# A change to a kernel

A Trainium2 kernel in Tile for eight cores. Each change is traced through the code before it is run; then its result is given, and at the end why.

## The inputs

From the reference program:

~~~python
D_MODEL = 1024
BATCH = 1
SEQ = 512
DEPTH = 2
N_MIXERS = 2
EPS = 1e-6
BLOCK = 128
RET_HEADS = D_MODEL // 256
RET_DK = 256
RET_DV = 2 * RET_DK
RET_QK = RET_HEADS * RET_DK
RET_V = RET_HEADS * RET_DV
RET_IN = 2 * RET_QK + 2 * RET_V
ROPE_BASE = 10000.0
SB_HEADS = D_MODEL // 64
SB_DH = 64
SB_IN = 3 * SB_HEADS * SB_DH
D_FF = 2816
CONV_W = 3
kernel_name = "hybrid_retention_stickbreaking_convffn"
_drawn_inputs = setup_float32
def setup_float32(seed: int = 0) -> dict:
    key = jax.random.key(0)
    ks = jax.random.split(key, 16)
    n_ret = (DEPTH + 1) // 2
    n_sb = DEPTH // 2
    nrm = lambda k, shape, fan_in: jax.random.normal(k, shape, jnp.float32) * fan_in ** -0.5
    gain = lambda k, shape: 1.0 + 0.02 * jax.random.normal(k, shape, jnp.float32)
    return {
        "x": jax.random.normal(ks[0], (BATCH, SEQ, D_MODEL), jnp.float32),
        "ret_norm": gain(ks[1], (n_ret, D_MODEL)),
        "ret_w_in": nrm(ks[2], (n_ret, D_MODEL, RET_IN), D_MODEL),
        "ret_w_out": nrm(ks[3], (n_ret, RET_V, D_MODEL), RET_V),
        "sb_norm": gain(ks[4], (n_sb, D_MODEL)),
        "sb_w_in": nrm(ks[5], (n_sb, D_MODEL, SB_IN), D_MODEL),
        "sb_w_out": nrm(ks[6], (n_sb, SB_HEADS * SB_DH, D_MODEL), SB_HEADS * SB_DH),
        "ffn_norm": gain(ks[7], (DEPTH, D_MODEL)),
        "ffn_w_up": nrm(ks[8], (DEPTH, D_MODEL, 2 * D_FF), D_MODEL),
        "ffn_conv_w": nrm(ks[9], (DEPTH, CONV_W, 2 * D_FF), CONV_W),
        "ffn_conv_b": 0.02 * jax.random.normal(ks[10], (DEPTH, 2 * D_FF), jnp.float32),
        "ffn_w_down": nrm(ks[11], (DEPTH, D_FF, D_MODEL), D_FF),
        "final_norm": gain(ks[12], (D_MODEL,)),
    }
def setup_float32(seed=0):
    import zlib
    import numpy as np
    out = dict(_drawn_inputs(seed))
    spreads = {}
    factors = {'sb_norm': 5.093, 'ffn_norm': 3.006, 'ffn_conv_b': 3.062, 'final_norm': 2.89}
    for name, (base, spread) in spreads.items():
        noise = np.random.default_rng([zlib.crc32(name.encode()), seed]).standard_normal(out[name].shape)
        drawn = base * np.exp(spread * noise) if base else spread * noise
        out[name] = __import__('jax').numpy.asarray(drawn.astype(out[name].dtype))
    for name, factor in factors.items():
        out[name] = (out[name] * factor).astype(out[name].dtype)
    return out
def setup_inputs():
    return {k: jnp.asarray(v).astype(jnp.bfloat16) for k, v in setup_float32(0).items()}
~~~

## The kernel

This version passes the check below.

~~~python
import ml_dtypes
import numpy as np
import concourse.bass as bass
from concourse import mybir
A = mybir.ActivationFunctionType
O = mybir.AluOpType
AX = mybir.AxisListType
F32 = mybir.dt.float32
B16 = mybir.dt.bfloat16
RANKS = ("core_a", "core_b", "hbm")
EPS = 1e-6
T = 256
E = 2
FT = (128, 128, 96)
def input_shard_spec():
    return {
        "x": (None, None, RANKS),
        "ret_norm": (None, RANKS),
        "sb_norm": (None, RANKS),
        "ffn_norm": (None, RANKS),
        "final_norm": (RANKS,),
        "ret_w_out": (None, RANKS, None),
        "sb_w_out": (None, RANKS, None),
        "ffn_w_down": (None, RANKS, None),
    }
def _tables():
    i = np.arange(128)
    ident = (i[:, None] == i[None, :]).astype(np.float32)
    after = -(i[:, None] > i[None, :]).astype(np.float32)
    mask = np.where(i[:, None] >= i[None, :], -1e30, 0.0).astype(np.float32)
    mats = np.concatenate([ident, after, -np.ones((128, 128)), mask, np.ones((128, 128))], 1)
    pos = np.arange(512, dtype=np.float64)
    freq = 10000.0 ** (-np.arange(0, 256, 2, dtype=np.float64) / 256)
    ang = freq[:, None] * pos[None, :]
    j = np.arange(512)
    dec = []
    for h in range(4):
        lg = np.log(1.0 - 2.0 ** (-5.0 - h))
        d = j[None, :] - i[:, None]
        dec.append(np.where(d >= 0, np.exp(np.maximum(d, 0) * lg) / 16.0, 0.0))
    b = lambda a: np.ascontiguousarray(a).astype(ml_dtypes.bfloat16)
    trig = np.concatenate([np.cos(ang), np.sin(ang)], 1)
    return b(mats), trig.astype(np.float32), np.stack(dec).astype(np.float32)
def kernel(tc, ins, outs):
    nc = tc.nc
    V, S, P, G = nc.vector, nc.scalar, nc.tensor, nc.gpsimd
    mats_d, trig_d, dec_d = _tables()
    mats_d = nc.inline_tensor(mats_d, "k_mats")
    trig_d = nc.inline_tensor(trig_d, "k_trig")
    dec_d = nc.inline_tensor(dec_d, "k_dec")
    with (
        tc.sbuf_pool(name="keep", bufs=1) as keep,
        tc.sbuf_pool(name="work", bufs=2) as work,
        tc.psum_pool(name="pmm", bufs=6) as pmm,
        tc.psum_pool(name="psm", bufs=2) as psm,
    ):
        def kt(shape, dt, name):
            return keep.tile(shape, dt, name=name)
        share = {"ab": "p1", "ex": "p2", "ll": "gf", "ob": "av"}
        def wt(shape, dt, name):
            return work.tile(shape, dt, name=name, tag=share.get(name, name))
        def bank(name="mm"):
            return pmm.tile([128, 2, T], F32, name=name, tag="mm")
        def small(shape, name, dt=F32):
            return psm.tile(shape, dt, name=name, tag="sm")
        xin = kt([128, 4, 128], B16, "xin")
        mats = kt([128, 5, 128], B16, "mats")
        xsrc = ins["x"][0].rearrange("(b p) f -> p b f", p=128)
        nc.sync.dma_start(out=xin[:, 0:2], in_=xsrc[:, 0:2])
        nc.scalar.preload_act_table_set("silu_and_others")
        nc.scalar.dma_start(out=mats[:], in_=mats_d[:, :].rearrange("p (m c) -> p m c", m=5))
        nc.sync.dma_start(out=xin[:, 2:4], in_=xsrc[:, 2:4])
        IDN, AFT, NEG, MSK, ONE = (mats[:, i, :] for i in range(5))
        gains = kt([128, 5], B16, "gains")
        gainf = kt([128, 5], F32, "gainf")
        def load_gain(c, after=None):
            g = (ins["ret_norm"][0], ins["ffn_norm"][0], ins["sb_norm"][0], ins["ffn_norm"][1], ins["final_norm"][:])[c]
            d = nc.scalar.dma_start(out=gains[:, c : c + 1], in_=g.rearrange("(p o) -> p o", o=1))
            if after is not None:
                sync_after(d, after)
            G.tensor_copy(gainf[:, c : c + 1], gains[:, c : c + 1])
        load_gain(0)
        pid = nc.sync.partition_id()
        head = nc.sync.snap(pid // 2)
        wr = kt([128, 8, 4, 256], B16, "wr")
        rw = ins["ret_w_in"][0].rearrange("(k p) c -> p k c", p=128)
        def sync_after(load, *others):
            for o in others:
                if o is not None:
                    tc.add_manual_dep(
                        load.ins, o.ins.name,
                        mybir.DependencyInfo(mybir.DependencyClass.Sync, mybir.DependencyReason.DATA),
                        reason="keep the DMA queues clear for the exchanges",
                    )
        def load_wr(j, after=None):
            off = (head * 256, 1024 + head * 256, 2048 + pid * 256, 4096 + pid * 256)[j]
            sync_after(nc.sync.dma_start(out=wr[:, :, j, :], in_=rw[:, :, bass.ds(off, 256)]), after)
        trig = kt([128, 2, 512], F32, "trig")
        dec = kt([128, 512], F32, "dec")
        wro = kt([128, 2, 1024], B16, "wro")
        crow = kt([16, 352], B16, "crow")
        conv = kt([128, 3, 16], F32, "conv")
        wup = [kt([128, 8, 2, 352], B16, f"wup{l}") for l in range(2)]
        wdn = [kt([128, 3, 1024], B16, f"wdn{l}") for l in range(2)]
        wsb = kt([128, 8, 3, 128], B16, "wsb")
        wso = kt([128, 1024], B16, "wso")
        def load(after, out, in_):
            d = nc.sync.dma_start(out=out, in_=in_)
            sync_after(d, after)
        def load_k(after):
            load_wr(1, after)
            load(after, trig[:], trig_d[:, :].rearrange("p (m c) -> p m c", m=2))
            load_wr(2, after)
            load_wr(3, after)
        def load_ret(after):
            for c in range(1, 5):
                load_gain(c, after)
            load(after, dec[:], dec_d[bass.ds(head, 1), :, :].rearrange("o p c -> p (o c)"))
            load(after, wro[:], ins["ret_w_out"][0].rearrange("(k p) c -> p k c", p=128))
            for l in range(2):
                for gv in range(2):
                    r = (l * 2 + gv) * 4
                    off = gv * 2816 + pid * 352
                    load(after, crow[r : r + 3, :], ins["ffn_conv_w"][l][:, bass.ds(off, 352)])
                    load(after, crow[r + 3 : r + 4, :], ins["ffn_conv_b"][l : l + 1, bass.ds(off, 352)])
        def load_up(l, kk, after):
            src = ins["ffn_w_up"][l].rearrange("(k p) c -> p k c", p=128)
            for gv in range(2):
                load(after, wup[l][:, kk, gv, :], src[:, kk, bass.ds(gv * 2816 + pid * 352, 352)])
        def load_down(l, after):
            src = ins["ffn_w_down"][l]
            load(after, wdn[l][:, 0:2, :], src[0:256, :].rearrange("(k p) c -> p k c", p=128))
            load(after, wdn[l][0:96, 2, :], src[256:352, :])
        def load_stick(j, after):
            if j < 3:
                src = ins["sb_w_in"][0].rearrange("(k p) c -> p k c", p=128)
                load(after, wsb[:, :, j, :], src[:, :, bass.ds(j * 1024 + pid * 128, 128)])
            else:
                load(after, wso[:], ins["sb_w_out"][0])
        half = kt([128, 2], F32, "nhalf")
        V.memset(half[:], -0.5)
        N_X = 18
        hs = [kt([128, T + E], B16, f"hs{h}") for h in range(2)]
        hr = [kt([128, 8, T + E], B16, f"hr{h}") for h in range(2)]
        as4 = [kt([128, 8, T + E], B16, f"as{h}") for h in range(2)]
        ar4 = [kt([128, 8, T + E], B16, f"ar{h}") for h in range(2)]
        shared = [t[:] for t in hr + ar4]
        xres = kt([128, 512], F32, "xres")
        qT = kt([128, 2, 512], B16, "qT")
        kT = kt([128, 2, 512], B16, "kT")
        vv = kt([128, 4, 256], B16, "vv")
        sqk = kt([128, 2, 2], F32, "sqk")
        steps = kt([128, 2, 2], F32, "steps")
        usb = [kt([128, 6, T + 2], F32, f"usb{h}") for h in range(2)]
        V.memset(usb[0][:, :, 0:2], 0.0)
        qS = kt([128, 2, 512], B16, "qS")
        G.memset(qS[:], 0.0)
        kS = kt([128, 512], B16, "kS")
        vS = kt([128, 4, 128], B16, "vS")
        with tc.collective(replica_groups=[list(range(8))], shared_outs=shared, sems=N_X) as cc:
            sems = list(cc.sems)
            todo = []
            def then_load(last):
                if todo:
                    for f, *a in todo.pop(0):
                        f(*a, last)
            def gather(dst, src):
                sem = sems.pop()
                inc = cc.remote_dma_broadcast_einops(dst, src, remote_sem=sem, repeat="R p f -> S p R f")
                cc.wait_inc(sem, inc, acquire=[dst])
            def alltoall(dst, src):
                sem = sems.pop()
                inc = cc.remote_dma_broadcast_einops(dst, src, remote_sem=sem, rearrange="R p S f -> S p R f")
                cc.wait_inc(sem, inc, acquire=[dst])
            def norm_scale(s, h):
                x = xres[:, h * T : (h + 1) * T]
                sq = wt([128, T], B16, "sq")
                V.tensor_mul(sq[:], x, x)
                S.activation(hs[h][:, 0:T], x, A.Copy, scale=gainf[:, s : s + 1])
                return sq
            def norm_send(h, sq):
                ps = small([128, 2], "ss")
                for b in range(2):
                    P.matmul(ps[:, b : b + 1], sq[:, b * 128 : (b + 1) * 128], ONE[:, 0:1], start=True, stop=True)
                last = V.tensor_copy(hs[h][:, T : T + 2], ps[:])
                gather(hr[h][:], hs[h][:])
                then_load(last)
            def meansq(h):
                st = wt([128, 2], F32, "st")
                V.tensor_reduce(st[:], hr[h][:, :, T : T + 2].rearrange("p r j -> p j r"), AX.X, O.add)
                V.tensor_scalar(st[:], st[:], 1.0 / 1024, EPS, O.mult, O.add)
                return st
            def rsqrt_of(h):
                st = meansq(h)
                rs = wt([128, 2], F32, "rs")
                G.tensor_tensor(rs[:], st[:], half[:], O.pow)
                return rs
            def spread(rs):
                hl = wt([128, 2, 2], B16, "rhl")
                V.tensor_copy(hl[:, 0, :], rs[:])
                V.tensor_sub(hl[:, 1, :], rs[:], hl[:, 0, :])
                ps = small([128, T], "rsp")
                for b in range(2):
                    for i in range(2):
                        P.matmul(ps[:, b * 128 : (b + 1) * 128], hl[:, i, b : b + 1].to_broadcast([128, 128]), IDN, start=i == 0, stop=i == 1)
                out = wt([128, T], F32, "rsb")
                S.copy(out[:], ps[:])
                return out
            def proj(ps, w, src, n=128):
                for k in range(8):
                    P.matmul(ps, w(k), src[:, k, 0:T], start=k == 0, stop=k == 7)
            def add_reduced(ps, h):
                x = xres[:, h * T : (h + 1) * T]
                V.tensor_add(x, ps, x)
            def retention(h):
                src = hr[h]
                t0 = h * T
                def rope(ps, dst):
                    p1 = wt([128, 2, T], F32, "p1")
                    p2 = wt([128, 2, T], F32, "p2")
                    V.tensor_mul(p1[:], ps[:], trig[:, :, t0 : t0 + T])
                    for m in range(2):
                        V.tensor_mul(p2[:, m, :], ps[:, m, :], trig[:, 1 - m, t0 : t0 + T])
                    V.tensor_sub(dst[:, 0, t0 : t0 + T], p1[:, 0, :], p1[:, 1, :])
                    V.tensor_add(dst[:, 1, t0 : t0 + T], p2[:, 0, :], p2[:, 1, :])
                bq = bank()
                for m in range(2):
                    proj(bq[:, m, :], lambda k: wr[:, k, 0, m * 128 : (m + 1) * 128], src)
                st = meansq(h)
                rs = wt([128, 2], F32, "rs")
                G.tensor_tensor(rs[:], st[:], half[:], O.pow)
                yield "q"
                rope(bq, qT)
                yield "rq"
                bk = bank()
                for m in range(2):
                    proj(bk[:, m, :], lambda k: wr[:, k, 1, m * 128 : (m + 1) * 128], src)
                V.tensor_scalar(steps[:, h, :], st[:], EPS, None, O.mult)
                V.tensor_mul(sqk[:, h, :], rs[:], rs[:])
                yield "k"
                rope(bk, kT)
                yield "rk"
                bv = bank()
                for b in range(2):
                    for k in range(8):
                        P.matmul(bv[:, b, :], src[:, k, b * 128 : (b + 1) * 128], wr[:, k, 2, :], start=k == 0, stop=k == 7)
                S.copy(vv[:, 2 * h : 2 * h + 2, :], bv[:])
                rsb = spread(rs)
                yield "v"
                bg = bank()
                for m in range(2):
                    proj(bg[:, m, :], lambda k: wr[:, k, 3, m * 128 : (m + 1) * 128], src)
                yield "g"
                gs = wt([128, 2, T], F32, "gs")
                gf = wt([128, 2, T], F32, "gf")
                V.tensor_mul(gf[:], bg[:], rsb[:].unsqueeze(1).to_broadcast([128, 2, T]))
                S.activation(gs[:], gf[:], A.Silu)
                yield "gf"
                nb = 2 * h + 2
                sc = wt([128, 4, T], B16, "sc")
                for sb in range(nb):
                    lo = max(sb * 128 - t0, 0)
                    ps = bank("scp")
                    for m in range(2):
                        P.matmul(ps[:, 0, lo:T], kT[:, m, sb * 128 : (sb + 1) * 128], qT[:, m, t0 + lo : t0 + T], start=m == 0, stop=m == 1)
                    off = t0 + lo - sb * 128
                    V.scalar_tensor_tensor(sc[:, sb, lo:T], ps[:, 0, lo:T], sqk[:, sb // 2, sb % 2 : sb % 2 + 1], dec[:, off : off + T - lo], O.mult, O.mult)
                yield "s"
                bo = bank()
                for m in range(2):
                    for sb in range(nb):
                        lo = max(sb * 128 - t0, 0)
                        P.matmul(bo[:, m, lo:T], vv[:, sb, m * 128 : (m + 1) * 128], sc[:, sb, lo:T], start=sb == 0, stop=sb == nb - 1)
                y = wt([128, 2, T], B16, "y")
                V.tensor_mul(y[:], bo[:], gs[:])
                osq = wt([128, 2, T], B16, "osq")
                S.activation(osq[:], bo[:], A.Square)
                yield "o"
                dst = as4[h]
                for b in range(2):
                    for n in range(2):
                        ps = bank()
                        pf = ps[:].rearrange("p a c -> p (a c)")
                        for m in range(2):
                            P.matmul(pf, y[:, m, b * 128 : (b + 1) * 128], wro[:, m, n * 512 : (n + 1) * 512], start=m == 0, stop=m == 1)
                        o = dst[:, n * 4 : n * 4 + 4, b * 128 : (b + 1) * 128]
                        last = (S.copy if n or h == 0 else V.tensor_copy)(o, pf.rearrange("p (d c) -> p d c", d=4))
                    if b == 0:
                        pss = small([128, 2], "oss")
                        for c in range(2):
                            for m in range(2):
                                P.matmul(pss[:, c : c + 1], osq[:, m, c * 128 : (c + 1) * 128], ONE[:, 0:1], start=m == 0, stop=m == 1)
                        V.tensor_copy(dst[:, :, T : T + 2], pss[:].unsqueeze(1).to_broadcast([128, 8, 2]))
                alltoall(ar4[h][:], dst[:])
                then_load(last)
                yield "end"
            def ret_reduce(h):
                rv = ar4[h]
                st = wt([128, 4, 2], F32, "st4")
                V.tensor_add(st[:], rv[:, 0:8:2, T : T + 2], rv[:, 1:8:2, T : T + 2])
                V.scalar_tensor_tensor(st[:], st[:], 1.0 / 512, steps[:, h : h + 1, :].to_broadcast([128, 4, 2]), O.mult, O.add)
                rs = wt([128, 4, 2], F32, "rs4")
                for b in range(2):
                    G.tensor_tensor(rs[:, :, b], st[:, :, b], half[:, 0:1].to_broadcast([128, 4]), O.pow)
                yield "p"
                dg = wt([128, 2, 4, 128], B16, "dg4")
                for b in range(2):
                    for hd in range(4):
                        V.tensor_scalar(dg[:, b, hd, :], IDN, rs[:, hd, b : b + 1], None, O.mult)
                yield "d"
                ps = bank()
                for b in range(2):
                    for r in range(8):
                        P.matmul(ps[:, 0, b * 128 : (b + 1) * 128], rv[:, r, b * 128 : (b + 1) * 128], dg[:, b, r // 2, :], start=r == 0, stop=r == 7)
                add_reduced(ps[:, 0, :], h)
                sq = norm_scale(1, h)
                yield "r"
                norm_send(h, sq)
                yield "end"
            def reduce(s, h):
                ps = bank()
                for r in range(8):
                    P.matmul(ps[:, 0, :], IDN, ar4[h][:, r, 0:T], start=r == 0, stop=r == 7)
                add_reduced(ps[:, 0, :], h)
                sq = norm_scale(s, h)
                yield "r"
                norm_send(h, sq)
                yield "end"
            def taps(m, n, l, gv, j):
                c = (l * 2 + gv) * 4 + j
                return conv[0:n, m, c : c + 1]
            def ffn(l, h):
                src = hr[h]
                u = usb[h]
                rsb = None
                ys = wt([128, 3, T], B16, "ys")
                held = []
                def mul():
                    if held:
                        m, n, sg, c = held.pop()
                        (G if m < 2 else V).tensor_mul(ys[0:n, m, :], sg[0:n], c[0:n])
                for m, n in enumerate(FT):
                    ps = bank()
                    for gv in range(2):
                        proj(ps[0:n, gv, :], lambda k: wup[l][:, k, gv, m * 128 : m * 128 + n], src)
                        if m == 2 and gv == 0:
                            yield "h"
                    yield "m"
                    if rsb is None:
                        rsb = spread(rsqrt_of(h))
                        yield "n"
                    j = slice(2 * m, 2 * m + 2)
                    cs = []
                    for gv in range(2):
                        i = 2 * m + gv
                        V.tensor_mul(u[0:n, i, 2 : 2 + T], ps[0:n, gv, :], rsb[0:n])
                        c0 = wt([128, T], F32, f"c0{gv}")
                        S.activation(c0[0:n], u[0:n, i, 2 : 2 + T], A.Identity, bias=taps(m, n, l, gv, 3), scale=taps(m, n, l, gv, 2))
                        cs.append(c0)
                    mul()
                    if m < 2:
                        t = wt([128, T], F32, "ct")
                        S.activation(t[0:n], u[0:n, 2 * m + 1, 0:T], A.Copy, scale=taps(m, n, l, 1, 0))
                    for d in (1, 2):
                        for gv in range(2):
                            if d == 2 and gv and m < 2:
                                G.tensor_add(cs[1][0:n], cs[1][0:n], t[0:n])
                                continue
                            V.scalar_tensor_tensor(
                                cs[gv][0:n], u[0:n, 2 * m + gv, 2 - d : 2 - d + T], taps(m, n, l, gv, 2 - d), cs[gv][0:n], O.mult, O.add
                            )
                    sg = wt([128, T], F32, "sg")
                    S.activation(sg[0:n], cs[0][0:n], A.Silu)
                    if h == 0:
                        G.tensor_copy(usb[1][0:n, j, 0:2], u[0:n, j, T : T + 2])
                    held.append((m, n, sg, cs[1]))
                    if m < 2:
                        mul()
                    yield "c"
                dst = as4[h]
                pss = [bank() for i in range(4)]
                def down(m, i):
                    n = FT[m]
                    for j in range(2):
                        d = 2 * i + j
                        P.matmul(pss[i][:, j, :], wdn[l][0:n, m, d * 128 : (d + 1) * 128], ys[0:n, m, :], start=m == 0 and j == 0, stop=m == 2 and j == 1)
                for i in range(4):
                    down(0, i)
                mul()
                for i in range(4):
                    down(1, i)
                yield "d"
                mul()
                for i in range(4):
                    down(2, i)
                    last = (V.tensor_copy if i % 2 else S.copy)(dst[:, 2 * i : 2 * i + 2, 0:T], pss[i][:])
                alltoall(ar4[h][:, :, 0:T], dst[:, :, 0:T])
                then_load(last)
                yield "end"
            def stick(h):
                src = hr[h]
                t0 = h * T
                nb = 2 * h + 2
                bqk = bank()
                for j in range(2):
                    proj(bqk[:, j, :], lambda k: wsb[:, k, j, :], src)
                rs = rsqrt_of(h)
                rsb = spread(rs)
                for hd in range(2):
                    hp = slice(hd * 64, hd * 64 + 64)
                    V.scalar_tensor_tensor(qS[hp, hd, t0 : t0 + T], bqk[hp, 0, :], 0.125, rsb[hp], O.mult, O.mult)
                V.tensor_mul(kS[:, t0 : t0 + T], bqk[:, 1, :], rsb[:])
                yield "qk"
                bv = bank()
                for b in range(2):
                    for k in range(8):
                        P.matmul(bv[:, 0, b * 128 : (b + 1) * 128], src[:, k, b * 128 : (b + 1) * 128], wsb[:, k, 2, :], start=k == 0, stop=k == 7)
                for b in range(2):
                    S.activation(vS[:, 2 * h + b, :], bv[:, 0, b * 128 : (b + 1) * 128], A.Copy, scale=rs[:, b : b + 1])
                yield "v"
                los = [max(sb * 128 - t0, 0) for sb in range(nb)]
                sp = wt([128, 4, 2, T], B16, "sp")
                ls = wt([128, 4, 2, T], B16, "ls")
                av = wt([128, 4, 2, T], B16, "av")
                zs = {}
                for sb in reversed(range(nb)):
                    ps = zs[sb] = bank("z")
                    lo = los[sb]
                    diag = sb * 128 >= t0
                    P.matmul(ps[:, :, lo:T], kS[:, sb * 128 : (sb + 1) * 128], qS[:, :, t0 + lo : t0 + T], start=True, stop=not diag)
                    if diag:
                        P.matmul(ps[:, :, lo : lo + 128], IDN, MSK.unsqueeze(1).to_broadcast([128, 2, 128]), start=False, stop=True)
                yield "z"
                lls = {}
                def chain(sb):
                    lo = los[sb]
                    z = zs[sb][:, :, lo:T]
                    ab = wt([128, 2, T], F32, "ab")[:, :, lo:T]
                    ex = wt([128, 2, T], F32, "ex")[:, :, lo:T]
                    ll = lls[sb] = wt([128, 2, T], F32, "ll")[:, :, lo:T]
                    S.activation(ab, z, A.Abs)
                    S.activation(ex, ab, A.Exp, scale=-1.0)
                    S.activation(ll, ex, A.Ln, bias=1.0)
                def soft(sb):
                    lo = los[sb]
                    z = zs[sb][:, :, lo:T]
                    V.scalar_tensor_tensor(sp[:, sb, :, lo:T], z, 0.0, lls[sb], O.max, O.add)
                    V.scalar_tensor_tensor(ls[:, sb, :, lo:T], z, 0.0, lls[sb], O.min, O.subtract)
                def logs(sb):
                    lo = los[sb]
                    ps = bank("la")
                    mm = [(IDN, ls, sb), (AFT, sp, sb)] + [(NEG, sp, j) for j in reversed(range(sb + 1, nb))]
                    for i, (w, r, j) in enumerate(mm):
                        P.matmul(ps[:, :, los[j] : T], w, r[:, j, :, los[j] : T], start=i == 0, stop=i == len(mm) - 1)
                    S.activation(av[:, sb, :, lo:T], ps[:, :, lo:T], A.Exp)
                for sb in reversed(range(nb)):
                    chain(sb)
                    yield "c"
                    soft(sb)
                    yield "f"
                    if sb < nb - 1:
                        logs(sb + 1)
                        yield "l"
                logs(0)
                yield "l"
                oT = wt([128, T], B16, "oT")
                po = psm.tile([64, 2, T], F32, name="po", tag="sm")
                for hd in range(2):
                    for sb in range(nb):
                        lo = los[sb]
                        P.matmul(po[:, hd, lo:T], vS[:, sb, hd * 64 : hd * 64 + 64], av[:, sb, hd, lo:T], start=sb == 0, stop=sb == nb - 1)
                    (S.copy if hd else V.tensor_copy)(oT[hd * 64 : hd * 64 + 64, :], po[:, hd, :])
                yield "o"
                dst = as4[h]
                for i in range(4):
                    ps = bank()
                    for j in range(2):
                        d = 2 * i + j
                        P.matmul(ps[:, j, :], wso[:, d * 128 : (d + 1) * 128], oT[:], start=True, stop=True)
                    last = (S.copy if i % 2 else V.tensor_copy)(dst[:, 2 * i : 2 * i + 2, 0:T], ps[:])
                alltoall(ar4[h][:, :, 0:T], dst[:, :, 0:T])
                then_load(last)
                yield "end"
            def final(h):
                rd = bank()
                for r in range(8):
                    P.matmul(rd[:, 0, :], IDN, ar4[h][:, r, 0:T], start=r == 0, stop=r == 7)
                add_reduced(rd[:, 0, :], h)
                x = xres[:, h * T : (h + 1) * T]
                xg = wt([128, T], B16, "xg")
                S.activation(xg[:], x, A.Copy, scale=gainf[:, 4:5])
                sq = wt([128, T], B16, "sq")
                V.tensor_mul(sq[:], x, x)
                yield "r"
                ps = small([128, 2, 128], "xo", B16)
                for b in range(2):
                    P.transpose(ps[:, b, :], xg[:, b * 128 : (b + 1) * 128], IDN)
                S.copy(hs[h][:, 0:256], ps[:].rearrange("p b f -> p (b f)"))
                norm_send(h, sq)
                yield "t"
                rs = rsqrt_of(h)
                ob = wt([128, 2, 8, 128], B16, "ob")
                for b in range(2):
                    if b:
                        V.tensor_scalar(ob[:, b], hr[h][:, :, b * 128 : (b + 1) * 128], rs[:, b : b + 1], None, O.mult)
                    else:
                        S.activation(ob[:, b], hr[h][:, :, b * 128 : (b + 1) * 128], A.Copy, scale=rs[:, b : b + 1])
                    (nc.sync if b else nc.scalar).dma_start(
                        out=outs[0][0, h * T + b * 128 : h * T + (b + 1) * 128, :],
                        in_=ob[:, b].rearrange("p r f -> p (r f)"),
                    )
                yield "end"
            cold = bank("cold")
            def warm(n):
                for i in range(n):
                    P.matmul(cold[:, 0, :], IDN, mats[:, 0:2, :].rearrange("p a c -> p (a c)"), start=True, stop=True)
            streams = {}
            def go(script):
                for step in script.split():
                    name, to = step.split(".")
                    at = next(streams[name])
                    assert at == to, (step, at)
            todo += [
                [(load_k,)],
                [(load_ret,), (load_up, 0, slice(0, 8))],
                [(load_down, 0)],
                [(load_stick, 0)],
                [(load_stick, 1)],
                [(load_stick, 2)],
                [(load_stick, 3)],
                [(load_up, 1, slice(0, 4))],
                [(load_up, 1, slice(4, 8))],
                [(load_down, 1)],
            ]
            load_wr(0)
            warm(4)
            for h in range(2):
                ps = small([128, T], "xt", B16)
                for b in range(2):
                    P.transpose(ps[:, b * 128 : (b + 1) * 128], xin[:, 2 * h + b, :], IDN)
                V.tensor_copy(xres[:, h * T : (h + 1) * T], ps[:])
                sq = norm_scale(0, h)
                warm(4)
                norm_send(h, sq)
            warm(8)
            order = tc.manual_schedule(engines={mybir.EngineType.PE, mybir.EngineType.Activation, mybir.EngineType.DVE})
            with order:
                streams.update(
                    ra=retention(0), rb=retention(1), x1=ret_reduce(0), y1=ret_reduce(1),
                    fa=ffn(0, 0), fb=ffn(0, 1), x2=reduce(2, 0), y2=reduce(2, 1),
                    sa=stick(0), sb=stick(1), x3=reduce(3, 0), y3=reduce(3, 1),
                    ga=ffn(1, 0), gb=ffn(1, 1), x4=final(0), y4=final(1),
                )
                go("ra.q ra.rq ra.k ra.rk ra.v ra.g ra.gf")
                pc = small([128, 3, 16], "pc", B16)
                for m, n in enumerate(FT):
                    P.transpose(pc[0:n, m, :], crow[:, m * 128 : m * 128 + n], IDN[0:16, 0:16])
                V.tensor_copy(conv[:, 0:2, :], pc[:, 0:2, :])
                V.tensor_copy(conv[0:96, 2, :], pc[0:96, 2, :])
                go("ra.s rb.q ra.o rb.rq rb.k ra.end rb.rk rb.v rb.g x1.p rb.gf x1.d rb.s x1.r rb.o x1.end rb.end")
                go("fa.m fa.n y1.p fa.c y1.d fa.m fa.c fa.h y1.r fa.m y1.end fa.c fa.d")
                go("fb.m fb.n fa.end fb.c fb.m fb.c fb.h x2.r fb.m x2.end fb.c")
                nc.scalar.preload_act_table_set("natural_log_exp_and_others")
                go("fb.d sa.qk fb.end")
                go("sa.v sa.z sa.c sa.f sa.c y2.r y2.end sa.f sa.l sa.l sb.qk sb.v sa.o sb.z sb.c sa.end")
                go("sb.f sb.c sb.f sb.l sb.c sb.f sb.l sb.c x3.r x3.end sb.f sb.l sb.l")
                nc.scalar.preload_act_table_set("silu_and_others")
                go("sb.o sb.end ga.m ga.n ga.c ga.m ga.c ga.h y3.r ga.m y3.end ga.c ga.d")
                go("gb.m gb.n ga.end gb.c gb.m gb.c gb.h x4.r gb.m x4.t gb.c gb.d gb.end x4.end y4.r y4.t y4.end")
~~~

## The check

Each version is built for the chip and then run in the instruction-level simulator with its race detector on. The run must end, and the outputs must be finite and agree with the reference within bounds. A version can fail by a data race, a semaphore race, a deadlock, NaN or inf, wrong values, a read of memory that it has not written, or a refusal by the build. The simulator fills memory that was never written with NaN and refuses most reads of bytes that still belong to an earlier tile. Tile gives a tile its slot at its first write; tiles of one tag take their slots in the order in which the code first writes them, while other ready work may be reordered; a deadlock over slots is found when the kernel is built. The race detector takes semaphore waits and drains, with what follows from them, as order. Queue order serves between TensorE's matmuls and transposes, except in the row-tile case below; on another engine it does not order a compute instruction's write after an earlier compute instruction's read, whatever the distance. It also counts as data races, when nothing orders them, two engines on one PSUM bank and 32-partition quadrant, reads included; two matmuls from different row tiles of one tiling mode into one bank and quadrant; and two Pool instructions in which different Q7 cores both read or both write the same 16 partitions, the cores being counted from each operand's start partition. A wait on an engine's compute instruction covers its earlier compute instructions. Most reads of SBUF or PSUM bytes last written under another tensor's name are refused, padding included.

## Change 1, to the kernel above

~~~diff
--- before.py
+++ after.py
@@ -78,8 +78,8 @@
             d = nc.scalar.dma_start(out=gains[:, c : c + 1], in_=g.rearrange("(p o) -> p o", o=1))
             if after is not None:
                 sync_after(d, after)
-            G.tensor_copy(gainf[:, c : c + 1], gains[:, c : c + 1])
         load_gain(0)
+        G.tensor_copy(gainf[:, 0:1], gains[:, 0:1])
         pid = nc.sync.partition_id()
         head = nc.sync.snap(pid // 2)
         wr = kt([128, 8, 4, 256], B16, "wr")
@@ -182,7 +182,7 @@
                 ps = small([128, 2], "ss")
                 for b in range(2):
                     P.matmul(ps[:, b : b + 1], sq[:, b * 128 : (b + 1) * 128], ONE[:, 0:1], start=True, stop=True)
-                last = V.tensor_copy(hs[h][:, T : T + 2], ps[:])
+                last = S.copy(hs[h][:, T : T + 2], ps[:])
                 gather(hr[h][:], hs[h][:])
                 then_load(last)
             def meansq(h):
@@ -332,51 +332,64 @@
             def ffn(l, h):
                 src = hr[h]
                 u = usb[h]
-                rsb = None
                 ys = wt([128, 3, T], B16, "ys")
-                held = []
-                def mul():
-                    if held:
-                        m, n, sg, c = held.pop()
-                        (G if m < 2 else V).tensor_mul(ys[0:n, m, :], sg[0:n], c[0:n])
-                for m, n in enumerate(FT):
-                    ps = bank()
-                    for gv in range(2):
+                def up(m, gvs, ps):
+                    n = FT[m]
+                    for gv in gvs:
                         proj(ps[0:n, gv, :], lambda k: wup[l][:, k, gv, m * 128 : m * 128 + n], src)
-                        if m == 2 and gv == 0:
-                            yield "h"
-                    yield "m"
-                    if rsb is None:
-                        rsb = spread(rsqrt_of(h))
-                        yield "n"
-                    j = slice(2 * m, 2 * m + 2)
-                    cs = []
+                def evac(m, ps):
+                    n = FT[m]
                     for gv in range(2):
                         i = 2 * m + gv
                         V.tensor_mul(u[0:n, i, 2 : 2 + T], ps[0:n, gv, :], rsb[0:n])
                         c0 = wt([128, T], F32, f"c0{gv}")
                         S.activation(c0[0:n], u[0:n, i, 2 : 2 + T], A.Identity, bias=taps(m, n, l, gv, 3), scale=taps(m, n, l, gv, 2))
                         cs.append(c0)
-                    mul()
-                    if m < 2:
+                    if h == 0:
+                        G.tensor_copy(usb[1][0:n, 2 * m : 2 * m + 2, 0:2], u[0:n, 2 * m : 2 * m + 2, T : T + 2])
+                def conv_glu(m):
+                    n = FT[m]
+                    cg, cv = cs[2 * m : 2 * m + 2]
+                    if m == 0:
                         t = wt([128, T], F32, "ct")
-                        S.activation(t[0:n], u[0:n, 2 * m + 1, 0:T], A.Copy, scale=taps(m, n, l, 1, 0))
+                        S.activation(t[0:n], u[0:n, 1, 0:T], A.Copy, scale=taps(m, n, l, 1, 0))
                     for d in (1, 2):
-                        for gv in range(2):
-                            if d == 2 and gv and m < 2:
-                                G.tensor_add(cs[1][0:n], cs[1][0:n], t[0:n])
+                        for gv, c in ((0, cg), (1, cv)):
+                            if d == 2 and gv and m == 0:
+                                G.tensor_add(c[0:n], c[0:n], t[0:n])
                                 continue
                             V.scalar_tensor_tensor(
-                                cs[gv][0:n], u[0:n, 2 * m + gv, 2 - d : 2 - d + T], taps(m, n, l, gv, 2 - d), cs[gv][0:n], O.mult, O.add
+                                c[0:n], u[0:n, 2 * m + gv, 2 - d : 2 - d + T], taps(m, n, l, gv, 2 - d), c[0:n], O.mult, O.add
                             )
                     sg = wt([128, T], F32, "sg")
-                    S.activation(sg[0:n], cs[0][0:n], A.Silu)
-                    if h == 0:
-                        G.tensor_copy(usb[1][0:n, j, 0:2], u[0:n, j, T : T + 2])
-                    held.append((m, n, sg, cs[1]))
-                    if m < 2:
-                        mul()
-                    yield "c"
+                    S.activation(sg[0:n], cg[0:n], A.Silu)
+                    return lambda: (V if m else G).tensor_mul(ys[0:n, m, :], sg[0:n], cv[0:n])
+                cs = []
+                ps = [bank()]
+                up(0, (0, 1), ps[0])
+                yield "m"
+                rsb = spread(rsqrt_of(h))
+                yield "n"
+                evac(0, ps[0])
+                yield "e"
+                conv_glu(0)()
+                yield "c"
+                ps.append(bank())
+                up(1, (0, 1), ps[1])
+                yield "m"
+                evac(1, ps[1])
+                yield "e"
+                ps.append(bank())
+                up(2, (0,), ps[2])
+                yield "h"
+                up(2, (1,), ps[2])
+                yield "m"
+                conv_glu(1)()
+                yield "c"
+                evac(2, ps[2])
+                yield "e"
+                mul = conv_glu(2)
+                yield "c"
                 dst = as4[h]
                 pss = [bank() for i in range(4)]
                 def down(m, i):
@@ -384,11 +397,9 @@
                     for j in range(2):
                         d = 2 * i + j
                         P.matmul(pss[i][:, j, :], wdn[l][0:n, m, d * 128 : (d + 1) * 128], ys[0:n, m, :], start=m == 0 and j == 0, stop=m == 2 and j == 1)
-                for i in range(4):
-                    down(0, i)
-                mul()
-                for i in range(4):
-                    down(1, i)
+                for m in range(2):
+                    for i in range(4):
+                        down(m, i)
                 yield "d"
                 mul()
                 for i in range(4):
@@ -511,9 +522,11 @@
                     )
                 yield "end"
             cold = bank("cold")
+            still = kt([128, T], B16, "still")
+            V.memset(still[:], 0.0)
             def warm(n):
                 for i in range(n):
-                    P.matmul(cold[:, 0, :], IDN, mats[:, 0:2, :].rearrange("p a c -> p (a c)"), start=True, stop=True)
+                    P.matmul(cold[:, 0, :], still[:, 0:128], still[:], start=True, stop=True)
             streams = {}
             def go(script):
                 for step in script.split():
@@ -533,16 +546,17 @@
                 [(load_down, 1)],
             ]
             load_wr(0)
-            warm(4)
+            warm(12)
             for h in range(2):
                 ps = small([128, T], "xt", B16)
                 for b in range(2):
                     P.transpose(ps[:, b * 128 : (b + 1) * 128], xin[:, 2 * h + b, :], IDN)
                 V.tensor_copy(xres[:, h * T : (h + 1) * T], ps[:])
                 sq = norm_scale(0, h)
-                warm(4)
+                if h == 0:
+                    warm(4)
                 norm_send(h, sq)
-            warm(8)
+            warm(6)
             order = tc.manual_schedule(engines={mybir.EngineType.PE, mybir.EngineType.Activation, mybir.EngineType.DVE})
             with order:
                 streams.update(
@@ -555,15 +569,16 @@
                 pc = small([128, 3, 16], "pc", B16)
                 for m, n in enumerate(FT):
                     P.transpose(pc[0:n, m, :], crow[:, m * 128 : m * 128 + n], IDN[0:16, 0:16])
+                V.tensor_copy(gainf[:, 1:5], gains[:, 1:5])
                 V.tensor_copy(conv[:, 0:2, :], pc[:, 0:2, :])
                 V.tensor_copy(conv[0:96, 2, :], pc[0:96, 2, :])
                 go("ra.s rb.q ra.o rb.rq rb.k ra.end rb.rk rb.v rb.g x1.p rb.gf x1.d rb.s x1.r rb.o x1.end rb.end")
-                go("fa.m fa.n y1.p fa.c y1.d fa.m fa.c fa.h y1.r fa.m y1.end fa.c fa.d")
-                go("fb.m fb.n fa.end fb.c fb.m fb.c fb.h x2.r fb.m x2.end fb.c")
+                go("fa.m fa.n y1.p fa.e fa.c y1.d fa.m fa.e fa.h y1.r fa.m y1.end fa.c fa.e fa.c fa.d")
+                go("fb.m fb.n fa.end fb.e fb.c fb.m fb.e fb.h x2.r fb.m x2.end fb.c fb.e fb.c")
                 nc.scalar.preload_act_table_set("natural_log_exp_and_others")
                 go("fb.d sa.qk fb.end")
                 go("sa.v sa.z sa.c sa.f sa.c y2.r y2.end sa.f sa.l sa.l sb.qk sb.v sa.o sb.z sb.c sa.end")
                 go("sb.f sb.c sb.f sb.l sb.c sb.f sb.l sb.c x3.r x3.end sb.f sb.l sb.l")
                 nc.scalar.preload_act_table_set("silu_and_others")
-                go("sb.o sb.end ga.m ga.n ga.c ga.m ga.c ga.h y3.r ga.m y3.end ga.c ga.d")
-                go("gb.m gb.n ga.end gb.c gb.m gb.c gb.h x4.r gb.m x4.t gb.c gb.d gb.end x4.end y4.r y4.t y4.end")
+                go("sb.o sb.end ga.m ga.n ga.e ga.c ga.m ga.e ga.h y3.r ga.m y3.end ga.c ga.e ga.c ga.d")
+                go("gb.m gb.n ga.end gb.e gb.c gb.m gb.e gb.h x4.r gb.m x4.t gb.c gb.e gb.c gb.d gb.end x4.end y4.r y4.t y4.end")
~~~

### Trace

1. The hunks in order.
- `load_gain`: the Pool copy into `gainf` leaves the helper. Column 0 keeps a Pool copy at the call.
- `norm_send`: the copy of `ss` (PSUM, tag `sm`) into `hs[h][:, T:T+2]` moves from Vector to Scalar, so `last` is a Scalar instruction.
- `ffn`: the loop becomes `up`, `evac`, `conv_glu` and a new yield `e`. Touched: `c00`, `c01`, `ct`, `sg`, `ys`, `usb`, the `mm` banks.
- `down`: products 0 and 1 run in one loop.
- `still` [128,256] bf16 is new and feeds `warm`; the warm counts change.
- `V.tensor_copy(gainf[:, 1:5], gains[:, 1:5])` is new in the ordered block.
- The four scripts of `go` change.

2. Gains: who writes columns 1 to 4 before they are read? `todo` is popped once per exchange. The first `norm_send` pops `load_k`; the second pops `load_ret`, which runs `load_gain(c, after)` for 1 to 4. Both calls are traced before the ordered block, so the four DMAs precede the new Vector copy in the trace, and that copy waits for them by data dependency. The first reader is `norm_scale(1, 0)` in `x1.r`, traced later. Column 4 is read in `final`. The operands are SBUF, bf16 to fp32, 128 partitions, all legal for Vector. Column 0 is written by Pool before `norm_scale(0, 0)`.

3. Does the gain DMA, issued on the Scalar queue, now wait on a Scalar instruction in a way that locks? `last` is `S.copy` of the second `norm_send`; `sync_after(d, after)` makes the DMA follow it. The copy needs the `ss` matmuls, which need `sq` and the mean-column `ONE`. None of these needs the gains in columns 1 to 4. The edge runs from an earlier instruction to a later one, so no cycle forms. The Vector copy then needs only those DMAs.

4. `norm_send` on Scalar: legality and order. The source is fp32 PSUM and the output bf16 in SBUF. The Trainium skill's PSUM page lets ScalarE read PSUM, and restricts narrow dtypes only on writes to PSUM, so the form is legal. `hs[h][:, 0:T]` is also written by Scalar, and `gather(hr[h][:], hs[h][:])` reads both parts through tracked tile accesses. In `final`, `S.copy(hs[h][:, 0:256], ...)` does not overlap columns 256 and 257. Could the in-order Scalar queue block? At `y2.end`, `sa.c` has put Abs, Exp and Ln ahead, which need only `z` and each other. The matmuls for `ss` need `sq`, written in `y2.r`. The copy completes. Copy being present in both preloaded sets is what the Trainium skill's ScalarE page says of cheap functions. Nothing blocks.

5. Do the scripts match the generator? `ffn` yields m, n, e, c, m, e, h, m, c, e, c, d, end. For `fa`: m n e c m e h m c e c d, then `fa.end` in the next line. For `fb`: m n, e c m e h m c e c, then d and end. `ga` and `gb` give the same thirteen. The assertion in `go` holds for each.

6. Are closure names bound in time? `evac` reads `rsb` and `cs`; `rsb = spread(rsqrt_of(h))` and `cs = []` both run before `evac(0, ps[0])`. `conv_glu` binds its own `m`, `n`, `sg`, `cv`, so the deferred `mul` of m = 2 keeps n = 96. `cs[2*m:2*m+2]` picks entries 0–1, 2–3, 4–5, in append order.

7. Slots of `c00` and `c01`, two each. First trip: `evac(0)` takes slot A, and `conv_glu(0)()` ends its use. `evac(1)` takes B. `conv_glu(1)()` runs before `evac(2)`, which takes A, free after the Pool product of m = 0. `fa.end` runs `mul()` for m = 2 before `fb.e`. `fb` m = 0 takes B, released by `fa` m = 1; `fb` m = 1 takes A, released at `fa.end`. At most two are live. `sg` follows the same count: `fa` m = 2 is released at `fa.end`, before `fb.c`. `ct` is used once per stream. `ys` has two slots, for `fa` and `fb`, and `ga` reuses a freed one.

8. PSUM banks, six of tag `mm`. `bank()` is [128,2,256] fp32, 2048 bytes. At `fa.h`, `ps[1]` was already read by `evac(1)`; `ps[2]` and the bank of `y1.r` are live. At `fa.d`, `ps[2]` is read, and four `pss` are live. `fb.m` adds one: five. `fa.end` drains the four before `x2.r`. At `fb.d sa.qk` again four plus one. `cold` ends with `warm(6)`, before the ordered block needs many. The list `ps` keeping Python references does not alter release, which follows accessors. No shortage shows.

9. Convolution values. For m = 0, d = 2, gv = 1: Pool adds `t`, which is `u[0:n, 1, 0:T]` times tap 0. For m = 1 and 2 Vector adds `u[0:n, 2m+1, 0:T]` times tap 0. For d = 1 the slice is 1 to 257 with tap 1. The bias and tap 2 come from the Identity activation. All three taps and the bias are applied once, as before. `ys` m = 0 is produced by Pool, 1 and 2 by Vector; each is written before `down` reads it, m = 2 by `mul()` before `down(2, i)`.

10. Halo: is `usb[1][..., 0:2]` written before its reader and after the previous layer's? `evac` traces the Pool copy after both `V.tensor_mul` for that m, so columns 256 and 257 exist. For m = 2 only 96 partitions are copied and only 96 are read. The readers in `fb` and `gb` follow in the trace. The overwrite in `ga` follows `fb`'s reads in the trace, and the earlier position still lies beyond all of `fb`; the tracked write-after-read adds the wait. All Pool operands start at partition 0, so each 16 partitions stay with the same core.

11. Exchange buffers: moving the halo and convolution does not change the eighteen exchanges. `hr[0]` is regathered at `x2.end`, after `ar4[0]` has arrived from every core, and each core sends that only after its own `fa` products have consumed `hr[0]`. The count of semaphores popped stays 18.

12. `warm`: `still` is filled by `V.memset` before the first matmul under the same name. `still[:, 0:128]` gives 128 stationary columns and the moving side 256, into `cold[:, 0, :]` of 256. Each has `start=True`. `cold` is never read. Growth is 512 bytes per partition.

13. `down` order: for each `pss[i]`, `start` is set only at m = 0, j = 0, so the bank's bits are cleared once and j = 1 overwrites disjoint columns; m = 1 and 2 add. The new loop visits m = 0 for all four banks, then m = 1, unchanged in substance.

14. Weighing: no fault was followed to a failure. The riskiest new access is the reuse of `c00`/`c01` slot A by `evac(2)`; it closes because `conv_glu(0)()` precedes it and `conv_glu(1)()` is drawn before it too. Next is the gain DMA waiting on its own queue's copy, closed in step 3. The forecast is that the version passes.

Verdict before the run: it passes the check (chance of passing: 88 in 100).

### Result

The version passed the check.

## Why change 1 passed

A near version read memory that it had not written, or went out of bounds:

~~~text
concourse.bass_interp.WorkerFailure: Worker process crashed during simulation: 1 (exit code 1), 3 (exit code 1), 4 (exit code 1), 5 (exit code 1), 7 (exit code 1), 8 (exit code 1)
Worker 1 raised RuntimeError: Attempt to read data for sbuf tensor ys_587 (id: 75) accessed memory that's uninitialized
(The other workers' errors are in this exception's `raised`, and on stderr.)
~~~

From that version to this one:

~~~diff
--- before.py
+++ after.py
@@ -402,4 +402,5 @@
                         down(m, i)
                 yield "d"
+                mul()
                 for i in range(4):
                     down(2, i)
~~~

`conv_glu` does not write `ys`; it returns `lambda: (V if m else G).tensor_mul(ys[0:n, m, :], sg[0:n], cv[0:n])`. Blocks 0 and 1 are called on the spot, `conv_glu(0)()` and `conv_glu(1)()`. Block 2 is only stored, `mul = conv_glu(2)`, so `ys[0:96, 2, :]` has one writer: the `mul()` after `yield "d"`. `down(2, i)` then reads `ys[0:n, m, :]` with n = 96 in all four banks. The place easiest to break is that deferred call.

The near version differs only by that line. There `down(2, i)` reads a third of `ys` that nothing wrote, and worker 1 stopped with "Attempt to read data for sbuf tensor ys_587 (id: 75) accessed memory that's uninitialized". The message does not name the reading instruction; the first `down(2, i)` matmul is the likely one, since `down(0, i)` and `down(1, i)` read written thirds. The deciding rule, that most reads of never-written memory are refused, comes from the message and the stated check.

Before the change, the `mul()` between the `down(0, i)` and `down(1, i)` loops popped block 2 from `held`, and the `mul()` after `yield "d"` found `held` empty. The new code drops the first call, so the product of block 2 now rests on the second alone. In script order `fa.end` and `gb.end` come after `fa.c` and `gb.c`, so `sg` and `cv` are written when the product runs.

The trace in hindsight. The forecast was right. Step 9 decided it: "m = 2 by `mul()` before `down(2, i)`", with step 6 showing that the stored lambda keeps its own m, n, `sg` and `cv`. Recounts agree: thirteen yields per `ffn` stream, eighteen exchanges, columns 256 and 257, 512 bytes for `still`, five live banks. Step 14 ranks the `c00`/`c01` slot reuse as riskiest and passes over the deferred product, where the near version broke. The pass settles for the check the doubts on slots, banks, the halo copy and the gain DMA; a chip run was not run.

To carry over. When a loop is unrolled into helpers and one returns its last write as a stored closure, find the call of that closure for each block and check that it precedes the first read of that slice.
